# A change to a kernel

A Trainium2 kernel in raw Bass. Each change is traced through the code before it is run; then its result is given, and at the end why.

## The inputs

From the reference program:

~~~python
D_MODEL = 1024
BATCH = 1
SEQ = 512
DEPTH = 1
DEC_BATCH = 8
DEC_SEQ = 4
PAST_LEN = 2048
PAGE_SIZE = 128
MIX_WIDTH = D_MODEL
GROUP_WIDTH = MIX_WIDTH // 4
CONV_W = 4
MOBA_HEADS = 4
MOBA_DH = GROUP_WIDTH // MOBA_HEADS
MOBA_BLOCK = 256
MOBA_TOPK = 3
MOBA_QBLOCK = 128
SSM_HEADS = 4
SSM_HEADDIM = GROUP_WIDTH // SSM_HEADS
SSM_GROUPS = 2
SSM_DSTATE = 128
SSM_CHUNK = 128
SSM_CONV_DIM = GROUP_WIDTH + 2 * SSM_GROUPS * SSM_DSTATE
HGRN_HEADS = 4
HGRN_DK = GROUP_WIDTH // HGRN_HEADS
HGRN_DV = GROUP_WIDTH // HGRN_HEADS
GDN_HEADS = 4
GDN_DK = GROUP_WIDTH // GDN_HEADS
GDN_DV = GROUP_WIDTH // GDN_HEADS
GDN_CONV_DIM = 3 * GROUP_WIDTH
LIN_CHUNK = 64
N_MEM = 256
X_HEADS = 4
X_DH = D_MODEL // X_HEADS
FFN_HIDDEN = -(-8 * D_MODEL // (3 * 256)) * 256
IN_COLS = sum(IN_SIZES)
kernel_name = 'hybrid_moba_ssd_hgrn2_gdn_decoder_step'
~~~

The reference program's inputs, by name, type and shape:

~~~text
x_prompt: float32 [1, 512, 1024]
x_sample: float32 [8, 4, 1024]
mem_prompt: float32 [1, 256, 1024]
cache_moba_k: float32 [1, 160, 128, 4, 64]
cache_moba_v: float32 [1, 160, 128, 4, 64]
page_table: int32 [8, 16]
cache_mem_k: float32 [1, 8, 256, 4, 256]
cache_mem_v: float32 [1, 8, 256, 4, 256]
state_ssm_conv: float32 [1, 8, 3, 768]
state_ssm: float32 [1, 8, 4, 64, 128]
state_hgrn: float32 [1, 8, 4, 64, 64]
state_gdn_conv: float32 [1, 8, 3, 768]
state_gdn: float32 [1, 8, 4, 64, 64]
n_mix_pre: float32 [1, 1024]
n_mix_post: float32 [1, 1024]
w_in: float32 [1, 1024, 3852]
w_out: float32 [1, 1024, 1024]
ssm_conv_w: float32 [1, 4, 768]
ssm_conv_b: float32 [1, 768]
ssm_dt_bias: float32 [1, 4]
ssm_a_log: float32 [1, 4]
ssm_d: float32 [1, 4]
ssm_norm: float32 [1, 256]
hgrn_lb_raw: float32 [1, 256]
hgrn_norm: float32 [1, 64]
gdn_conv_w: float32 [1, 4, 768]
gdn_a_log: float32 [1, 4]
gdn_dt_bias: float32 [1, 4]
gdn_norm: float32 [1, 64]
n_x_pre: float32 [1, 1024]
n_x_post: float32 [1, 1024]
mem_norm: float32 [1, 1024]
w_xq: float32 [1, 1024, 1024]
w_xkv: float32 [1, 1024, 2048]
w_xo: float32 [1, 1024, 1024]
n_f_pre: float32 [1, 1024]
n_f_post: float32 [1, 1024]
w_gu: float32 [1, 1024, 5632]
w_down: float32 [1, 2816, 1024]
~~~

## The kernel

This version passes the check below. Parts that the changes do not touch are left out, as marked.

~~~python
from contextlib import ExitStack
import concourse.bass as bass
from concourse import mybir
F32 = mybir.dt.float32
F32R = mybir.dt.float32r
I32 = mybir.dt.int32
ALU = mybir.AluOpType
ACT = mybir.ActivationFunctionType
AXX = mybir.AxisListType.X
P = 128
D = 1024
KD = D // P
SEQ = 512
NB, TS = 8, 4
NS = NB * TS
T = SEQ + NS
HT = T // 2
# ... lines 18 to 38 left out
TILES = [(i * P, P, 7) for i in range(SEQ // P)] + [(SEQ, NS, 2)]
NT = len(TILES)
R_MIXPRE, R_MIXPOST, R_XPRE, R_XPOST, R_MEM, R_FPRE, R_FPOST = [8 * i for i in range(7)]
R_SCW, R_GCW, R_SCB, R_SNORM, R_HNORM, R_GNORM, R_SD = 56, 80, 104, 110, 112, 113, 114
NROWS = 116
def build(nc, a, o):
# ... lines 45 to 48 left out
    def S(name):
        if name not in sems:
            sems[name] = ctx.enter_context(nc.semaphore(name))
        return sems[name]
    with ctx:
        def sb(name, shape, dt=F32):
            return ctx.enter_context(nc.sbuf_tensor(name, shape, dt))
# ... lines 56 to 58 left out
        XT = sb("XT", [P, KD, T])
        XN, XN_R = sb2("XN", [P, KD * T])
        OM, OM_R = sb2("OM", [P, KD, T])
        PROJ, PROJ_R = sb2("PROJ", [P, NPROJ * T])
        NW, NH, WSZ = 3, 3, 8 * P
# ... lines 64 to 70 left out
        SM = sb("SM", [P, 400])
        PTAB = sb("PTAB", [1, P], I32)
        PS = [ctx.enter_context(nc.psum_tensor(f"PS{i}", [P, 2, 512], F32)) for i in range(4)]
        def bank(i):
            return PS[i // 2][:, i % 2, :]
        def pair(i):
            return PS[i][:, :, 0:HT]
# ... lines 78 to 99 left out
        xn = XN[:, :].rearrange("p (c t) -> p c t", t=T)
        c = Carver(CN)
        ident = c(P)
        ones = c(P)
# ... lines 104 to 113 left out
        eps = c(1)
        root_tmp = c(1)
        prm = SM[:, 0:NROWS]
        sm = Carver(SM, NROWS)
        head4 = sm(8)
        def par(r):
            return prm[:, r:r + 1]
# ... lines 121 to 123 left out
        win = a["w_in"][0]
        first = {}
# ... lines 126 to 167 left out
        def split_hi(s, upto, end=None):
            for n in range(parts_made["hi"], min(upto, len(chunks) if end is None else end)):
                _, nk, ncol, _, _ = chunks[n]
                s.wait_ge(S(f"weights_in{n % NW}"), 16 * (n // NW + 1))
                if n in ring_at and ring_at[n] >= NH:
                    before = ring[ring_at[n] - NH]
                    s.wait_ge(S(chunks[before][3]), chunks[before][4])
                nc.scalar.activation(hi_lo(n)[0], raw_chunk(n), ACT.Copy)\
                    .then_inc(S("weights_hi"), 1)
                parts_made["hi"] = n + 1
        def split_lo(g, upto):
            for n in range(parts_made["lo"], min(upto, len(chunks))):
                _, nk, ncol, _, _ = chunks[n]
                g.wait_ge(S("weights_hi"), n + 1)
                nc.gpsimd.tensor_tensor(hi_lo(n)[1], raw_chunk(n), hi_lo(n)[0].bitcast(F32), ALU.subtract).then_inc(S("weights_split"), 1)
# ... lines 183 to 191 left out
        def mm(out, lhsT, rhs, start, stop):
            return nc.tensor.matmul(out, lhsT, rhs, start=start, stop=stop, skip_group_check=True)
        def tr(out, in_, k):
            return nc.tensor.transpose(out, in_, ident[0:k, 0:k])
# ... lines 196 to 198 left out
        def link(ins, e="v"):
            links[e] += 1
            ins.then_inc(S(chain_name[e]), 1)
            chain_eng[e].wait_ge(S(chain_name[e]), links[e])
        def after(eng, name):
            eng.wait_ge(S("stage_ended"), 3 * (STAGES.index(name) + 1))
        V, A, G = nc.vector, nc.scalar, nc.gpsimd
        cumtok = sm(NT, 8)
        tok_ms = sm(NT)
        rsq = sb("RSQ", [P, T])
        mp_dist = rsq[:, 0:SEQ]
        UPS = sb("UPS", [P, 12 * NB * 7])
        ups = UPS[:, :].rearrange("p (c b w) -> p c b w", c=12, b=NB)
# ... lines 212 to 215 left out
        x_tok = carve(PROJ, 0, 4, D)
        xs_tok = carve(PROJ, 4 * D, D)
        rows_in = carve(PROJ, 5 * D, P)
        cs_tok = carve(PROJ, 6 * D, 2, 768)
# ... lines 220 to 342 left out
        def load_pages(eng, quarters):
            early = {}
            for n in quarters:
# ... lines 346 to 355 left out
                else:
                    after(eng, "win")
# ... lines 358 to 361 left out
        JOBS = ((0, 0, 2, "s"), (1, 0, 4, "s"), (0, 1, 3, "s"), (1, 1, 5, "s"), (2, 0, 6, "s"), (3, 0, 7, "s"), (4, 0, 0, "s"),
                (2, 1, 1, "v"), (3, 1, 2, "s"), (4, 1, 4, "v"))
        def jobs_of(e):
            return [n for n, job in enumerate(JOBS) if job[3] == e]
        def result_sync(sp):
            for n, (i, hf, _, e) in enumerate(JOBS):
                sp.wait_ge(S("turned_out_" + e), (1 if e == "s" else 10) + jobs_of(e).index(n) + 1)
                dst = o["y_p"][0, i * P:(i + 1) * P, :] if i < 4 else o["y_s"].rearrange("b t d -> (b t) d")
                sp.dma_start(dst[:, hf * 512:(hf + 1) * 512], y_tok[0:TILES[i][1], i, hf * 512:(hf + 1) * 512]).then_inc(S("y_stored"), 16)
            sp.wait_ge(S("y_stored"), 16 * len(JOBS))
        @block.sync
        def _(sp):
            def ld(dst, src, name):
                sp.dma_start(dst, src).then_inc(S(name), 16)
            for i in range(4):
                ld(x_tok[:, i, :], a["x_prompt"][0, i * P:(i + 1) * P, :], "x_in")
            ld(xs_tok[0:NS, :], a["x_sample"].rearrange("b t d -> (b t) d"), "x_in")
            for r, n in ((R_MIXPRE, "n_mix_pre"), (R_MIXPOST, "n_mix_post"), (R_XPRE, "n_x_pre"),
# ... lines 380 to 391 left out
            for i, c0 in enumerate((COL_DT, COL_B, COL_A)):
                if i == 0:
                    sp.wait_ge(S("consts"), 1)
                ld(w_small[:, :, 32 * i:32 * i + H], win.rearrange("(k p) n -> p k n", p=P)[:, :, c0:c0 + H], "params_in")
            load_chunks(sp, 0, first["wkv"])
            sp.wait_ge(S("kv_out"), NT)
# ... lines 398 to 403 left out
            sp.wait_ge(S("pages_in"), 16)
            load_pages(sp, [n for n in range(NPG) if issuer(n) == "sync"])
            sp.dma_start(s_h0, a["state_ssm"][0].rearrange("b (c e) q n -> (e q) b c n", e=2)).then_inc(S("state_in"), 16)
            load_pages(sp, [n for n in range(NPG, 64) if issuer(n) == "sync"])
            after(sp, "ssm")
            sp.wait_ge(S("ssm_states_out"), 32)
            sp.dma_start(t_s0, a["state_hgrn"][0].rearrange("b (c e) k v -> (e k) b c v", e=2)).then_inc(S("state_in"), 16)
# ... lines 411 to 414 left out
            sp.wait_ge(S("g_inverted"), 1)
            sp.dma_start(t_s0, a["state_gdn"][0].rearrange("b (c e) k v -> (e k) b c v", e=2)).then_inc(S("state_in"), 16)
            load_chunks(sp, first["wkv"] + NW, first["wxo"] + NW)
            after(sp, "gdn")
            for n in range(16):
# ... lines 420 to 422 left out
                if n >= 4:
                    if n < 12:
                        sp.wait_ge(S("satt_turned"), 64 + 4 * (n - 3))
                    else:
                        sp.wait_ge(S("satt_pv"), 1 + n - 11)
# ... lines 428 to 434 left out
        def g_constants(g):
# ... lines 436 to 441 left out
            fill(ident, [[-1, P]], 0, 1, ALU.not_equal, 1.0).then_inc(S("consts"), 1)
# ... lines 443 to 479 left out
        def g_prompt_table(g):
            L = lambda ins: link(ins, "g")
            g.wait_ge(S("normed"), KD)
            L(G.iota(mp_dist.bitcast(I32), pattern=[[1, SEQ]], base=-384, channel_multiplier=-1))
            L(G.tensor_copy(mp_dist, mp_dist.bitcast(I32)))
            fill(mp_dist, [[-1, SEQ]], 384, 1, ALU.is_ge, NEG).then_inc(S("mp_table"), 1)
# ... lines 486 to 502 left out
        def tt(out, x, y, op):
            return V.tensor_tensor(out, x, y, op)
        def bc(ap, shape):
            return ap.to_broadcast(shape)
        nsq = carve(SC, 0, KD, T)
# ... lines 508 to 514 stand in the diff
        xn_lo = XN_R[:, :].rearrange("p (k t) -> p k t", t=T)
        tile_of = lambda b: (lambda k: b[:, k, :])
        proj_r = PROJ_R[:, :].rearrange("p (k t) -> p k t", t=T)
        sc_r = SC_R[:, 0:16 * T].rearrange("p (k t) -> p k t", t=T)
        xq_r = PROJ_R[:, 6 * D:6 * D + KD * T].rearrange("p (k t) -> p k t", t=T)
        INPUTS = {
            "win": (tile_of(xn), tile_of(sc_hi), tile_of(xn_lo)),
            "wkv": (None, lambda k: PROJ_R[:, 6 * D + k * MEM:6 * D + (k + 1) * MEM] if k < 5 else SC_R[:, 7360 + (k - 5) * MEM:7360 + (k - 4) * MEM],
# ... lines 523 to 529 left out
        def part_hi(s, name, k):
            x, hi, _ = INPUTS[name]
            if name in NORMED_BEFORE:
                s.wait_ge(S("normed"), NORMED_BEFORE[name] + k + 1)
            A.activation(hi(k), x(k), ACT.Copy).then_inc(S("part_hi"), 1)
        def part_lo(v, name, k):
            x, hi, lo = INPUTS[name]
            v.wait_ge(S("part_hi"), IN_BEFORE[name] + k + 1)
            tt(lo(k), x(k), hi(k).bitcast(F32), ALU.subtract).then_inc(S("part_lo"), 1)
        def parts_scalar(s, name):
            for k in range(KD):
                part_hi(s, name, k)
# ... lines 542 to 547 left out
        def halves(ap):
            return ap.rearrange("p (j t) -> p j t", j=2)
# ... lines 550 to 555 left out
        GAINS = ((R_MIXPOST, R_XPRE), (R_XPOST, R_FPRE), (R_FPOST, None))
# ... lines 557 to 564 left out
        def post_sum_tensor(pe, run, j):
            pe.wait_ge(S("norm_sq_v"), 4 + 2 * run + j + 1)
# ... lines 567 to 569 left out
            mm(bank(j)[:, 0:c_.stop - c_.start], ones, ysq[run][:, KD - 1, c_], False, True).then_inc(S("norm_sum"), 1)
        def pre_sum_tensor(pe, run, j):
            pe.wait_ge(S("pre_acc"), 2 * run + j + 1)
            mm(bank(j)[:, 0:HT], ones, nsq[:, 0, TOKENS[run][j]], True, True).then_inc(S("norm_sum"), 1)
        def y_gemm_tensor(pe, name, i0=0):
            run, n0 = RUN[name], first[name]
            for i in range(i0, KD - LAST):
# ... lines 577 to 579 left out
                for k in range(KD):
                    if i == 0 and k == 0:
                        pe.wait_ge(S("part_lo"), IN_BEFORE[name] + KD + 1)
# ... lines 583 to 597 left out
        def next_start_tensor(pe, run, mm_sem):
            name = NEXT[run]
            n0 = first[name]
            for j in range(2):
                for i in range(LAST):
                    wh, wl = weights(pe, n0 + i)
                    for k in range(KD):
                        if i == 0:
                            pe.wait_ge(S("part_lo"), IN_BEFORE[name] + KD * j + k + 1)
                        last = tile_mm(pe, half_bank(name, i, j, 1), name, wh, wl, TOKENS[run][j], [k], 0, 0, KD - 1)
                        if j == 0 and i == 0 and k == 2:
                            post_sum_tensor(pe, run, 1)
                    if j == 1:
# ... lines 611 to 617 stand in the diff
                wh, wl = weights(pe, first["wxq"] + i)
                if i >= 4:
                    pe.wait_ge(S("gemm_out_v"), NPROJ // 2 + i - 3)
# ... lines 621 to 623 left out
        def wxq_vector(v):
            for i in range(KD):
                v.wait_ge(S("gemm_mm"), GEMM_MM["wxq"] + i + 1)
                tt(halves(xq[:, i, :]), pair((i + 1) % 4), halves(rsq[:, 0:T]), ALU.mult).then_inc(S("gemm_out_v"), 1)
        def wxq_scalar(s):
            split_hi(s, first["wxo"] + NH)
        def y_unit_scalar(name, i, j=None):
            run = RUN[name]
            if j is None:
                A.activation(halves(xn[:, i, :]), pair(i % 4), ACT.Copy)
                A.activation(halves(ysq[run][:, i, :]), pair(i % 4), ACT.Square).then_inc(S("gemm_out_s"), 1)
            else:
                if i < KD - 1:
                    A.activation(xn[:, i, TOKENS[run][j]], half_bank(name, i, j), ACT.Copy)
                A.activation(ysq[run][:, i, TOKENS[run][j]], half_bank(name, i, j), ACT.Square).then_inc(S("gemm_out_s"), 1)
# ... lines 639 to 645 stand in the diff
            s.wait_ge(S("residual"), 2 * KD * run + KD * j + k + 1)
            A.activation(INPUTS[NEXT[run]][1](k)[:, TOKENS[run][j]], XT[:, k, TOKENS[run][j]], ACT.Copy,
                         scale=par(GAINS[run][1] + k)).then_inc(S("part_hi"), 1)
        def x_square_scalar(run, j, k):
            A.activation(nsq[:, k, TOKENS[run][j]], XT[:, k, TOKENS[run][j]], ACT.Square).then_inc(S("norm_sq_s"), 1)
        def y_gemm_scalar(s, name):
            run, n0 = RUN[name], first[name]
            A.activation(root_tmp, eps, ACT.Sqrt)
# ... lines 654 to 679 left out
            split_hi(s, first[NEXT[run]] + 6)
        def y_sum_vector(v, run, i, c_):
            link(tt(ysq[run][:, 0, c_], ysq[run][:, 0, c_], ysq[run][:, i, c_], ALU.add))
        def x_lo_vector(v, run, j, k):
            _, hi, lo = INPUTS[NEXT[run]]
            v.wait_ge(S("part_hi"), IN_BEFORE[NEXT[run]] + KD * j + k + 1)
            V.scalar_tensor_tensor(lo(k)[:, TOKENS[run][j]], XT[:, k, TOKENS[run][j]], par(GAINS[run][1] + k),
# ... lines 687 to 693 stand in the diff
                if run == 2:
                    last.then_inc(S("residual"), 1)
                    continue
                link(last)
                tt(XT[:, k, c_], XT[:, k, c_], xn[:, k, c_], ALU.add).then_inc(S("residual"), 1)
# ... lines 699 to 703 left out
        def wout_start_tensor(pe):
# ... lines 705 to 710 left out
            for i in range(LAST):
                wh, wl = weights(pe, first["wout"] + i)
                for k in range(6):
                    if i == 0:
                        pe.wait_ge(S("part_lo"), IN_BEFORE["wout"] + k + 1)
# ... lines 716 to 720 left out
            for i in range(LAST):
                wh, wl = weights(pe, first["wout"] + i)
                for k in range(6, KD):
                    if i == 0:
                        pe.wait_ge(S("part_lo"), IN_BEFORE["wout"] + k + 1)
# ... lines 726 to 729 left out
        def wout_start_scalar(s):
            def root(k):
                s.wait_ge(S("tail_sum"), 4 + k)
                A.activation(halves(g_qg[:, k, :]), pair(3), ACT.Ln, bias=eps, scale=1.0 / DH).then_inc(S("tail_root"), 1)
                s.wait_ge(S("tail_root"), 6 + 2 * k)
                A.activation(g_qg[:, k, :], g_qg[:, k, :], ACT.Exp, scale=-0.5).then_inc(S("tail_root"), 1)
# ... lines 736 to 741 left out
            for k in range(6, KD):
                s.wait_ge(S("normed"), KD + k - 5)
                part_hi(s, "wout", k)
            s.wait_ge(S("states_out"), 64)
        def wout_start_vector(v):
# ... lines 747 to 753 left out
            for c_ in range(2):
                v.wait_ge(S("tail_root"), 7 + 2 * c_)
                tt(Y[:, c_, :], Y[:, c_, :], g_qg[:, c_, :], ALU.mult).then_inc(S("normed"), 1)
            for k in range(6, KD):
                part_lo(v, "wout", k)
        def y_gemm_vector(v, name):
# ... lines 760 to 762 left out
            def tile_sum(i, j):
                v.wait_ge(S("gemm_out_s"), units + i + 1 + LAST * j)
                last = tt(ysq[run][:, 0, TOKENS[run][j]], ysq[run][:, 0, TOKENS[run][j]], ysq[run][:, i, TOKENS[run][j]], ALU.add)
                if i == KD - 2:
                    last.then_inc(S("norm_sq_v"), 1)
# ... lines 768 to 777 left out
                elif k == 3:
                    tile_sum(KD - LAST + 1, 1)
            x_vector(v, run, 0, beside)
# ... lines 781 to 787 stand in the diff
                c_ = TOKENS[run][j]
                for k in range(1, KD):
                    v.wait_ge(S("norm_sq_s"), 2 * KD * run + KD * j + k + 1)
# ... lines 791 to 794 left out
        def wdn_tensor(pe):
            units = UNITS_BEFORE[2]
            for i in range(KD):
                if i >= 4:
                    pe.wait_ge(S("gemm_out_s"), units + i - 3)
                if i < KD - 1:
                    for part in range(3):
                        wh, wl = weights(pe, first["wdn"] + 3 * i + part)
                        for k in range(8 * part, min(8 * part + 8, KF)):
                            if i == 0:
                                pe.wait_ge(S("part_lo"), IN_BEFORE["wdn"] + k + 1)
# ... lines 806 to 831 left out
        def wdn_vector(v):
            for i in range(1, KD - 1):
# ... lines 834 to 836 left out
                else:
                    tt(ysq[2][:, 0, :], ysq[2][:, 0, :], ysq[2][:, i, :], ALU.add).then_inc(S("norm_sq_v"), 2)
# ... lines 839 to 841 left out
        def result_tensor(pe):
            def turn(n, what, first_):
                i, hf, b, _ = JOBS[n]
                t0, w, _ = TILES[i]
# ... lines 846 to 848 left out
            def normed_turned(n):
                i, hf, _, _ = JOBS[n]
                pe.wait_ge(S("residual"), 4 * KD + (0 if i < 2 else KD) + 4 * hf + 4)
                turn(n, xn, False).then_inc(S("turned"), 1)
            turn(0, XT, True)
            post_sum_tensor(pe, 2, 1)
            for n in range(1, 4):
# ... lines 856 to 866 stand in the diff
        def result_evac(eng, copy, name, n):
            i, hf, b, _ = JOBS[n]
            w = TILES[i][1]
            eng.wait_ge(S("turned"), 11 + n + 1)
            copy(y_tok[0:w, i, hf * 512:(hf + 1) * 512], bank(b)[0:w, :]).then_inc(S(name), 1)
        def result_scalar(s):
            for n in jobs_of("s"):
                result_evac(s, scopy, "turned_out_s", n)
# ... lines 875 to 877 left out
        def params_loads_scalar(s):
            def ld(dst, src):
                s.dma_start(dst, src).then_inc(S("params_in"), 16)
            for w in range(4):
                ld(rows_in[R_SCW + 6 * w:R_SCW + 6 * w + 6, :], a["ssm_conv_w"][0, w].rearrange("(k p) -> k p", p=P))
                ld(rows_in[R_GCW + 6 * w:R_GCW + 6 * w + 6, :], a["gdn_conv_w"][0, w].rearrange("(k p) -> k p", p=P))
            ld(rows_in[R_SCB:R_SCB + 6, :], a["ssm_conv_b"].rearrange("o (k p) -> (o k) p", p=P))
            ld(rows_in[R_SNORM:R_SNORM + 2, :], a["ssm_norm"].rearrange("o (k p) -> (o k) p", p=P))
            for i in range(2):
                ld(rows_in[R_HNORM:R_HNORM + 1, i * DH:(i + 1) * DH], a["hgrn_norm"])
# ... lines 888 to 893 stand in the diff
                dst = tok_sq[:, i, :] if w == P else tok_sq_s[0:NS, :]
# ... lines 895 to 919 stand in the diff
            for job in range(8):
                i, hf = divmod(job, 2)
                for k in range(4):
                    last = tr(bank(job)[:, k * P:(k + 1) * P], x_tok[:, i, (4 * hf + k) * P:(4 * hf + k + 1) * P], P)
                last.then_inc(S("turned"), 1)
            pe.wait_ge(S("turned_out_v"), 1)
            for k in range(8):
# ... lines 927 to 936 stand in the diff
                v.wait_ge(S("turned"), job + 1)
                if job < 8:
                    i, hf = divmod(job, 2)
                    last = V.tensor_copy(XT[:, 4 * hf:4 * hf + 4, i * P:(i + 1) * P], bank(job).rearrange("p (k t) -> p k t", t=P))
                else:
                    last = V.tensor_copy(XT[:, :, SEQ:T], bank(0)[:, 0:8 * NS].rearrange("p (k t) -> p k t", t=NS))
# ... lines 943 to 953 stand in the diff
        def small_lo(v):
            v.wait_ge(S("weights_and_rates"), 1)
            tt(w_small_lo, w_small, w_small_hi.bitcast(F32), ALU.subtract)
        def vcopy(o_, i_):
            return V.tensor_copy(o_, i_)
        def scopy(o_, i_):
            return A.activation(o_, i_, ACT.Copy)
# ... lines 961 to 967 left out
        PAIRS_LEFT = 18
        def win_pair(q):
            return q % 4 if q < PAIRS_LEFT else 2 + q % 2
# ... lines 971 to 977 stand in the diff
                               operand("win", k, slice(j * HT, (j + 1) * HT)), k == 0, k == KD - 1)
            last.then_inc(S("raw_mm"), 1)
            pe.wait_ge(S("consts"), 2)
            prompt = moba_prompt_tensor(pe)
            for q in range(NPROJ):
                wh, wl = weights(pe, first["win"] + q)
                if q == 3:
                    pe.wait_ge(S("raw_out_v"), 2)
                    pe.wait_ge(S("raw_out_s"), 1)
                if q >= 4:
                    pe.wait_ge(S("gemm_out_s" if q % 2 == 0 else "gemm_out_v"), (q - (4 if q < PAIRS_LEFT + 2 else 2)) // 2 + 1)
                steps = MP_BESIDE.get(q, 0)
                for k in range(KD):
                    if q == 0:
                        pe.wait_ge(S("part_lo"), k + 1)
                    for j in range(2):
                        last = tile_mm(pe, PS[win_pair(q)][:, j, 0:HT], "win", wh, wl, slice(j * HT, (j + 1) * HT), [k], 0, 0, KD - 1)
                    if steps and k in ((2, 5), (1, 3, 5))[steps - 2]:
                        next(prompt)
                last.then_inc(S("gemm_mm"), 1)
            assert next(prompt, None) is None
        def win_vector(v):
# ... lines 1000 to 1002 left out
            for q in range(NPROJ):
# ... lines 1004 to 1009 left out
                V.tensor_copy(halves(win_dst(i)), pair(win_pair(q))).then_inc(S("gemm_out_v"), 1)
# ... lines 1011 to 1018 left out
        def win_scalar(s):
            rows = rows_scalar(s)
            next(rows)
            def even(q):
                i, before = WIN_ORDER[q], WIN_ORDER[q - 2]
# ... lines 1024 to 1029 stand in the diff
                    next(rows, None)
                if q >= 2 and before in CONV_OF:
                    silu_scalar(s, CONV_OF[before])
                    silu_scalar(s, CONV_OF[before] + 1)
            prompt = moba_prompt_scalar(s)
            for q in range(NPROJ):
                split_hi(s, q + NH, first["wkv"])
                for _ in range(MP_BESIDE.get(q, 0)):
                    next(prompt)
                s.wait_ge(S("gemm_mm"), q + 1)
                if q % 2 == 0:
                    even(q)
                split_hi(s, q + NH + 1, first["wkv"])
            assert next(prompt, None) is None
# ... lines 1044 to 1132 left out
        def moba_prompt_scalar(s):
# ... lines 1134 to 1140 left out
            def copy_(j):
# ... lines 1142 to 1147 left out
                A.activation(mp_pt[:, j % 2, 0:nk], bank(2)[:, 0:nk], ACT.Copy).then_inc(S("att_pt"), 1)
# ... lines 1149 to 1152 left out
        def moba_sample_tensor(pe):
# ... lines 1154 to 1194 left out
            tr(bank(5)[0:NS, 0:P], ms_own, P).then_inc(S("satt_pt"), 1)
# ... lines 1196 to 1292 left out
        def moba_sample_scalar(s):
            s.wait_ge(S("satt_rows"), 1)
            scopy(ms_own, bank(7)[:, 0:NS]).then_inc(S("ms_scores_out"), 1)
            yield
            for j in range(66):
                if j < 64:
# ... lines 1299 to 1301 left out
                    scopy(ms_kt[j % 2], bank(5 + j % 2)).then_inc(S("keys_turned_s"), 1)
                if j >= 2 and (j - 2) % 16 == 15:
                    s.wait_ge(S("satt_scored"), j - 1)
                    q = (j - 2) // 16
                    scopy(ms_s[:, q * 512:(q + 1) * 512], bank(7)).then_inc(S("ms_scores_out"), 1)
# ... lines 1307 to 1317 left out
            for i in range(4):
                s.wait_ge(S("satt_pt"), i + 1)
                scopy(st_all[:, 4 * i:4 * i + 4, :], bank(5 + i % 2).rearrange("p (n k) -> p n k", k=P)).then_inc(S("satt_pt_out"), 1)
                yield
            s.wait_ge(S("satt_pt"), 5)
            scopy(ms_pown[0:NS, :], bank(5)[0:NS, 0:P]).then_inc(S("satt_pt_out"), 1)
# ... lines 1324 to 1326 left out
        def rows_vector(v):
# ... lines 1328 to 1336 left out
            v.wait_ge(S("weights_and_rates"), 2)
# ... lines 1338 to 1362 left out
        def rows_scalar(s):
            s.wait_ge(S("raw_mm"), 1)
            A.activation(halves(rows[:, 2, :]), PS[3][32:32 + H, :, 0:HT], ACT.Exp, scale=-1.0).then_inc(S("raw_out_s"), 1)
            A.activation(head4[0:H, 4:5], head4[0:H, 0:1], ACT.Exp)
            A.activation(head4[0:H, 6:7], head4[0:H, 2:3], ACT.Exp).then_inc(S("weights_and_rates"), 1)
            yield
            s.wait_ge(S("rows_abs"), 1)
            A.activation(rows_t[:, 0:2, :], rows_t[:, 0:2, :], ACT.Exp, scale=-1.0).then_inc(S("rows_exp"), 1)
# ... lines 1371 to 1492 left out
        def ssm_tensor(pe):
            def pre(i):
                t0, w, _ = TILES[i]
# ... lines 1496 to 1585 left out
        def ssm_vector(v):
            def prep_decays(i):
                t0, w, _ = TILES[i]
# ... lines 1589 to 1591 left out
            def prep_products(i):
                t0, w, _ = TILES[i]
# ... lines 1594 to 1753 left out
        def tail_tensor(pe, run, att, kd, qe, vT, kbg, N):
            gdn = kbg is not None
            def turn(i):
                t0, w, _ = TILES[i]
# ... lines 1758 to 2001 left out
        def hgrn_tensor(pe):
# ... lines 2003 to 2005 left out
            for j in range(8):
# ... lines 2007 to 2009 left out
                for n_, (i, w) in enumerate(H_JOBS[j]):
# ... lines 2011 to 2015 left out
                    for h in range(4 if w == P else 2):
                        t0 = lo + (2 * (i // 2) + h // 2) * P if w == P else lo
# ... lines 2018 to 2055 left out
        def gdn_vector(v):
# ... lines 2057 to 2085 left out
            def subtracted(x):
# ... lines 2087 to 2094 left out
                else:
# ... lines 2096 to 2099 left out
                    tt(gtile(g_N, i, w), gtile(g_N, i, w), b3(b_ + 1), ALU.subtract).then_inc(S("g_tn"), 1)
# ... lines 2101 to 2121 left out
        def gdn_scalar(s):
            hgrn_norm_scalar(s, 0)
            for i, (t0, w, _) in enumerate(TILES):
# ... lines 2125 to 2127 left out
                if i < 4:
                    s.wait_ge(S("rows_spread"), 4 + i + 1)
                    A.activation(half(g_logd[:, i // 2, :], i % 2), bank(3 + 4 * (i % 2))[:, 0:HT], ACT.Copy).then_inc(S("rows_spread_out"), 1)
# ... lines 2131 to 2134 left out
            for x, (j, i, w) in enumerate(G_SEQ):
                if j > 1:
                    s.wait_ge(S("g_p1_mm"), x + 1)
                    A.activation(gtile(g_p1.rearrange("p a b -> p (a b)"), x % 4, w), bank(x % 4)[0:w, 0:H * w].rearrange("p (h l) -> p h l", l=w),
                                 ACT.Copy).then_inc(S("g_p1"), 1)
# ... lines 2140 to 2147 left out
        def gdn_tensor(pe):
            for i, (t0, w, _) in enumerate(TILES):
# ... lines 2150 to 2166 left out
                dec_tensor(pe, b_ + 2, 3, t0, w, w).then_inc(S("g_mm"), 1)
# ... lines 2168 to 2224 left out
        def mem_hi_scalar(s):
            _, hi, _ = INPUTS["wkv"]
            for k in range(KD):
                s.wait_ge(S("mem_turned"), k // 2 + 1)
                A.activation(hi(k), mem_at(k), ACT.Copy, scale=par(R_MEM + k)).then_inc(S("part_hi"), 1)
        def mem_lo_vector(v, k):
            _, hi, lo = INPUTS["wkv"]
            v.wait_ge(S("part_hi"), IN_BEFORE["wkv"] + k // 2 * 2 + 2)
            V.scalar_tensor_tensor(lo(k), mem_at(k), par(R_MEM + k), hi(k).bitcast(F32), ALU.mult, ALU.subtract).then_inc(S("part_lo"), 1)
        def mem_tensor(pe):
            for n in range(8):
                for kh in range(2):
                    w = weights(pe, first["wkv"] + 2 * n + kh)
                    if n == 0:
                        pe.wait_ge(S("part_lo"), IN_BEFORE["wkv"] + 4 * kh + 4)
# ... lines 2240 to 2265 left out
        def mem_scalar(s):
            for c_ in range(16):
                n, kh = divmod(c_, 2)
                split_hi(s, first["wkv"] + c_ + NH)
                if kh:
                    for mt in range(2):
                        s.wait_ge(S("kvm_mm"), 2 * n + mt + 1)
                        A.activation(mkv[:, mt, n * 256:(n + 1) * 256], bank(MEM_BANKS[mt])[:, 0:256], ACT.Copy,
                                     scale=mem_rs[:, mt:mt + 1]).then_inc(S("kvm_out"), 1)
                yield
            split_hi(s, first["wout"] + NH)
            for q in range(4):
                mt, kq = divmod(q, 2)
                s.wait_ge(S("mem_turned"), 4 + q + 1)
                A.activation(mkt[:, 4 * kq:4 * kq + 4, mt * P:(mt + 1) * P],
                             bank(MEM_BANKS[q % 2]).rearrange("p (k t) -> p k t", t=P), ACT.Copy).then_inc(S("kvm_out"), 1)
# ... lines 2282 to 2321 left out
        def cross_prompt_vector(v):
# ... lines 2323 to 2330 left out
            def out_(h):
                v.wait_ge(S("att_pv"), 16 + h + 1)
                for ft in range(2):
                    V.tensor_copy(OM[:, 2 * h + ft, 0:SEQ], bank(4 + ft)).then_inc(S("att_out"), 1)
# ... lines 2335 to 2407 left out
        def out_hi_scalar(s, k):
            A.activation(xq_r[:, k, 0:SEQ], OM[:, k, 0:SEQ], ACT.Copy).then_inc(S("part_hi"), 1)
        def out_lo_vector(v, k):
            v.wait_ge(S("part_hi"), IN_BEFORE["wxo"] + k + 1)
            tt(OM_R[:, k, 0:SEQ], OM[:, k, 0:SEQ], xq_r[:, k, 0:SEQ].bitcast(F32), ALU.subtract).then_inc(S("part_lo"), 1)
        def cross_sample_vector(v):
# ... lines 2414 to 2429 left out
            V.tensor_copy(cx_o[:, 0, :].rearrange("p (j n) -> p j n", j=2), PS[1][:, :, :]).then_inc(S("satt_o"), 1)
            v.wait_ge(S("satt_pv"), 1 + NB + 1)
            sample = bank(0)[:, 0:KD * NS].rearrange("p (k t) -> p k t", t=NS)
            v.wait_ge(S("part_hi"), IN_BEFORE["wxo"] + KD + 1)
            tt(OM_R[:, :, SEQ:T], sample, xq_r[:, :, SEQ:T].bitcast(F32), ALU.subtract).then_inc(S("part_lo"), 1)
        def cross_sample_scalar(s):
            for q in range(0, 32, 2):
# ... lines 2437 to 2439 left out
                scopy(cx_kt[:, q % 4, :], bank(q % 4)).then_inc(S("keys_turned_s"), 1)
# ... lines 2441 to 2447 left out
            scopy(cx_o[:, 1, 512:1024], bank(6)).then_inc(S("satt_exp"), 1)
            s.wait_ge(S("satt_pv"), 1 + NB + 1)
            A.activation(xq_r[:, :, SEQ:T], bank(0)[:, 0:KD * NS].rearrange("p (k t) -> p k t", t=NS), ACT.Copy).then_inc(S("part_hi"), 1)
# ... lines 2451 to 2472 left out
        def ff_vector(v):
            for t in range(KF):
# ... lines 2475 to 2477 left out
                tt(halves(f_g[:, t % 2, :]), pair((2 * t + 1) % 4), halves(rsq[:, 0:T]), ALU.mult).then_inc(S("ff_out"), 1)
# ... lines 2479 to 2481 left out
                tt(halves(hT[:, t, :]), pair((2 * t + 2) % 4), halves(rsq[:, 0:T]), ALU.mult).then_inc(S("ff_out"), 1)
# ... lines 2483 to 2486 left out
        def stage(eng, name, *work):
            n = STAGES.index(name)
            if n:
                eng.wait_ge(S("stage_ended"), 3 * n)
            for f in work:
                f()
            eng.drain().then_inc(S("stage_ended"), 1)
# ... lines 2494 to 2502 left out
                next(steps[lane])
            for lane in "mpun":
                assert next(steps[lane], None) is None
# ... lines 2506 to 2512 stand in the diff
                  lambda: wout_start_tensor(pe),
                  lambda: y_gemm_tensor(pe, "wout", LAST),
                  lambda: wxq_tensor(pe))
            stage(pe, "cross_prompt", lambda: cross_prompt_tensor(pe))
            stage(pe, "cross_sample", lambda: cross_sample_tensor(pe))
            stage(pe, "wxo",
                  lambda: y_gemm_tensor(pe, "wxo"),
                  lambda: ff_tensor(pe))
            stage(pe, "wdn", lambda: wdn_tensor(pe), lambda: result_tensor(pe))
# ... lines 2522 to 2529 stand in the diff
            stage(v, "wout",
                  lambda: wout_start_vector(v),
                  lambda: y_gemm_vector(v, "wout"),
                  lambda: wxq_vector(v))
            stage(v, "cross_prompt", lambda: cross_prompt_vector(v))
            stage(v, "cross_sample", lambda: cross_sample_vector(v))
            stage(v, "wxo",
                  lambda: v.wait_ge(S("mem_kv_out"), 64),
                  lambda: y_gemm_vector(v, "wxo"),
                  lambda: ff_vector(v))
            stage(v, "wdn", lambda: wdn_vector(v))
# ... lines 2541 to 2548 stand in the diff
                  lambda: wout_start_scalar(s),
                  lambda: y_gemm_scalar(s, "wout"),
                  lambda: wxq_scalar(s))
            stage(s, "cross_prompt", lambda: cross_prompt_scalar(s))
            stage(s, "cross_sample", lambda: cross_sample_scalar(s))
            stage(s, "wxo",
# ... lines 2555 to 2634 left out
~~~

## The check

Each version is built for the chip and then run in the instruction-level simulator with its race detector on. The run must end, and the outputs must be finite and agree with the reference within bounds. A version can fail by a data race, a semaphore race, a deadlock, NaN or inf, wrong values, a read of memory that it has not written, or a refusal by the build. The simulator fills memory that was never written with NaN and refuses most reads of bytes that still belong to an earlier tile.

## Change 1, to the kernel above

~~~diff
--- before.py
+++ after.py
@@ -508,7 +508,6 @@
         ysq = (nsq, nsq, OM)
         tok_sq = carve(SC, 0, 4, D)
         tok_sq_s = OM[:, 2:4, :].rearrange("p k t -> p (k t)")[:, 0:D]
-        tok_diag = OM[:, 0, :]
         IN_BEFORE = {"win": 0, "wkv": KD, "wout": 2 * KD, "wxq": 3 * KD, "wxo": 5 * KD, "wgu": 6 * KD + 1, "wdn": 8 * KD + 1}
         NORMED_BEFORE = {"win": 0}
         sc_hi = SC_R[:, KD * T:2 * KD * T].rearrange("p (k t) -> p k t", t=T)
@@ -611,7 +610,7 @@
                         last.then_inc(S(mm_sem), 1)
                         if i > 0:
                             pre_sum_tensor(pe, run, i - 1)
-            pe.wait_ge(S("norm_root"), 1 + 4 * run + 4)
+            pe.wait_ge(S("norm_root"), 4 + 4 * run + 4)
         def wxq_tensor(pe):
             next_start_tensor(pe, 0, "gemm_mm")
             for i in range(LAST, KD):
@@ -639,7 +638,7 @@
                 if i == KD - 1:
                     A.activation(xn[:, i, TOKENS[run][j]], half_bank(name, i, j), ACT.Copy)
         def root_half_scalar(s, run, step, j):
-            s.wait_ge(S("norm_sum"), 1 + 4 * run + step)
+            s.wait_ge(S("norm_sum"), 9 + 4 * run + step)
             c_ = TOKENS[run][j]
             A.activation(rsq[:, c_], bank(j)[:, 0:c_.stop - c_.start], ACT.Sqrt, bias=eps, scale=1.0 / D).then_inc(S("norm_root"), 1)
         def x_hi_scalar(s, run, j, k):
@@ -687,7 +686,7 @@
                                    hi(k)[:, TOKENS[run][j]].bitcast(F32), ALU.mult, ALU.subtract).then_inc(S("part_lo"), 1)
         def x_vector(v, run, j, beside):
             c_ = TOKENS[run][j]
-            v.wait_ge(S("norm_root"), 1 + 4 * run + j + 1)
+            v.wait_ge(S("norm_root"), 4 + 4 * run + j + 1)
             link(V.reciprocal(rsq[:, c_], rsq[:, c_]))
             for k in range(KD):
                 last = V.scalar_tensor_tensor(xn[:, k, c_], xn[:, k, c_], par(GAINS[run][0] + k), rsq[:, c_], ALU.mult, ALU.mult)
@@ -781,7 +780,7 @@
             x_vector(v, run, 1, lambda k: None)
             pre_sum_vector(v, run)
             for j in range(2):
-                v.wait_ge(S("norm_root"), 1 + 4 * run + 2 + j + 1)
+                v.wait_ge(S("norm_root"), 4 + 4 * run + 2 + j + 1)
                 link(V.reciprocal(rsq[:, TOKENS[run][j]], rsq[:, TOKENS[run][j]]))
         def pre_sum_vector(v, run):
             for j in range(2):
@@ -856,11 +855,11 @@
                 turn(n, XT, True)
             for n in range(4):
                 normed_turned(n)
-            pe.wait_ge(S("norm_root"), 1 + 8 + 2)
+            pe.wait_ge(S("norm_root"), 4 + 8 + 2)
             for n in range(4, 8):
                 turn(n, XT, True)
             for n in range(8, 10):
-                pe.wait_ge(S("turned_out_s"), 1 + n - 7)
+                pe.wait_ge(S("turned_out_s"), 2 + n - 7)
                 turn(n, XT, True)
             for n in range(4, 10):
                 normed_turned(n)
@@ -888,6 +887,7 @@
                 ld(rows_in[R_GNORM:R_GNORM + 1, i * DH:(i + 1) * DH], a["gdn_norm"])
         def token_squares_scalar(s):
             s.wait_ge(S("consts"), 1)
+            A.activation(root_tmp, eps, ACT.Sqrt)
             s.wait_ge(S("x_in"), 80)
             for i, (_, w, _) in enumerate(TILES):
                 src = x_tok[:, i, :] if w == P else xs_tok[0:NS, :]
@@ -895,25 +895,51 @@
                 last = A.activation(dst, src, ACT.Square, accum_out=tok_ms[0:w, i:i + 1])
             link(last, "s")
             A.activation(tok_ms, tok_ms, ACT.Sqrt, bias=eps, scale=1.0 / D).then_inc(S("norm_root"), 1)
-        def diagonal_vector(v):
+        def roots_vector(v):
             v.wait_ge(S("norm_root"), 1)
-            link(V.reciprocal(tok_ms, tok_ms))
-            for i, (t0, w, _) in enumerate(TILES):
-                last = V.tensor_scalar(tok_diag[0:w, t0:t0 + w], ident[0:w, 0:w], tok_ms[0:w, i:i + 1], None, ALU.mult)
-            last.then_inc(S("norm_sq_v"), 4)
-        def root_spread_tensor(pe):
-            pe.wait_ge(S("norm_sq_v"), 4)
-            for t0, t1, rows_ in ((0, P, P), (P, 2 * P, P), (2 * P, HT, P), (HT, 3 * P, P), (3 * P, SEQ, P), (SEQ, T, NS)):
-                j = t0 // HT
-                last = mm(PS[1][:, j, t0 - j * HT:t1 - j * HT], ones[0:rows_, :], tok_diag[0:rows_, t0:t1], True, True)
+            V.reciprocal(tok_ms, tok_ms).then_inc(S("norm_sq_v"), 2)
+            v.wait_ge(S("norm_sq_v"), 2)
+            v.wait_ge(S("turned"), 9)
+            for i in (1, 3):
+                V.tensor_scalar(x_tok[:, i, :], x_tok[:, i, :], tok_ms[:, i:i + 1], None, ALU.mult).then_inc(S("norm_sq_v"), 1)
+        def roots_scalar(s):
+            s.wait_ge(S("norm_sq_v"), 2)
+            s.wait_ge(S("turned"), 9)
+            A.activation(xs_tok[0:NS, :], xs_tok[0:NS, :], ACT.Copy, scale=tok_ms[0:NS, 4:5]).then_inc(S("norm_root"), 1)
+            for i in (0, 2):
+                A.activation(x_tok[:, i, :], x_tok[:, i, :], ACT.Copy, scale=tok_ms[:, i:i + 1]).then_inc(S("norm_root"), 1)
+        NORMED_BANKS = 5
+        def normed_samples_tensor(pe):
+            pe.wait_ge(S("norm_root"), 2)
+            for k in range(KD):
+                last = tr(bank(6)[:, k * NS:(k + 1) * NS], xs_tok[0:NS, k * P:(k + 1) * P], NS)
             last.then_inc(S("norm_sum"), 1)
-        def scale_vector(v):
+        def normed_tensor(pe, k):
+            if k == 0:
+                pe.wait_ge(S("norm_root"), 4)
+                pe.wait_ge(S("norm_sq_v"), 4)
+            if k >= NORMED_BANKS:
+                pe.wait_ge(S("part_lo"), k - NORMED_BANKS + 1)
+            for i in range(4):
+                last = tr(bank(k % NORMED_BANKS)[:, i * P:(i + 1) * P], x_tok[:, i, k * P:(k + 1) * P], P)
+            last.then_inc(S("norm_sum"), 1)
+        def win_samples_vector(v):
             v.wait_ge(S("norm_sum"), 1)
+            tt(xn[:, :, SEQ:T], bank(6)[:, 0:KD * NS].rearrange("p (k t) -> p k t", t=NS),
+               prm[:, R_MIXPRE:R_MIXPRE + KD].unsqueeze(2).to_broadcast((P, KD, NS)), ALU.mult).then_inc(S("normed"), KD)
+        def win_parts_scalar(s, k):
+            if k == 0:
+                s.wait_ge(S("normed"), KD)
+                A.activation(sc_hi[:, :, SEQ:T], xn[:, :, SEQ:T], ACT.Copy).then_inc(S("turned_out_s"), 1)
+            s.wait_ge(S("norm_sum"), k + 2)
+            A.activation(sc_hi[:, k, 0:SEQ], bank(k % NORMED_BANKS)[:, 0:SEQ], ACT.Copy, scale=par(R_MIXPRE + k)).then_inc(S("part_hi"), 1)
+        def win_parts_vector(v):
+            v.wait_ge(S("turned_out_s"), 1)
+            tt(xn_lo[:, :, SEQ:T], xn[:, :, SEQ:T], sc_hi[:, :, SEQ:T].bitcast(F32), ALU.subtract).then_inc(S("turned_out_v"), 1)
             for k in range(KD):
-                V.scalar_tensor_tensor(halves(xn[:, k, :]), halves(XT[:, k, :]), par(R_MIXPRE + k), pair(1), ALU.mult, ALU.mult).then_inc(S("normed"), 1)
-                if k:
-                    part_lo(v, "win", k - 1)
-            part_lo(v, "win", KD - 1)
+                v.wait_ge(S("part_hi"), k + 1)
+                V.scalar_tensor_tensor(xn_lo[:, k, 0:SEQ], bank(k % NORMED_BANKS)[:, 0:SEQ], par(R_MIXPRE + k),
+                                       sc_hi[:, k, 0:SEQ].bitcast(F32), ALU.mult, ALU.subtract).then_inc(S("part_lo"), 1)
         def inputs_tensor(pe):
             pe.wait_ge(S("consts"), 1)
             pe.wait_ge(S("x_in"), 80)
@@ -927,10 +953,11 @@
                 last = tr(bank(0)[:, k * NS:(k + 1) * NS], xs_tok[0:NS, k * P:(k + 1) * P], NS)
             last.then_inc(S("turned"), 1)
         def params_tensor(pe):
+            pe.wait_ge(S("turned_out_v"), 9)
             pe.wait_ge(S("params_in"), 16 * 34)
-            tr(bank(5)[:, 0:NROWS], rows_in[0:NROWS, :], NROWS).then_inc(S("turned"), 1)
+            tr(bank(7)[:, 0:NROWS], rows_in[0:NROWS, :], NROWS).then_inc(S("turned"), 1)
             for i in range(12):
-                last = tr(bank(4)[:, i * 24:(i + 1) * 24], cs_tok[0:24, i // 6, (i % 6) * P:(i % 6 + 1) * P], 24)
+                last = tr(bank(5)[:, i * 24:(i + 1) * 24], cs_tok[0:24, i // 6, (i % 6) * P:(i % 6 + 1) * P], 24)
             last.then_inc(S("turned"), 1)
         def inputs_evac(v):
             for job in range(9):
@@ -943,11 +970,11 @@
                 last.then_inc(S("turned_out_v"), 1)
         def params_vector(v):
             v.wait_ge(S("turned"), 10)
-            V.tensor_copy(prm, bank(5)[:, 0:NROWS]).then_inc(S("turned_out_v"), 1)
+            V.tensor_copy(prm, bank(7)[:, 0:NROWS]).then_inc(S("turned_out_v"), 1)
             v.wait_ge(S("turned_out_v"), 10)
         def params_scalar(s):
             s.wait_ge(S("turned"), 11)
-            scopy(ups[:, :, :, 0:3], bank(4)[:, 0:288].rearrange("p (c b w) -> p c b w", b=NB, w=3)).then_inc(S("turned_out_s"), 1)
+            scopy(ups[:, :, :, 0:3], bank(5)[:, 0:288].rearrange("p (c b w) -> p c b w", b=NB, w=3)).then_inc(S("turned_out_s"), 1)
         def small_hi(s):
             s.wait_ge(S("params_in"), 16 * 34)
             A.activation(w_small_hi, w_small, ACT.Copy).then_inc(S("weights_and_rates"), 1)
@@ -971,7 +998,15 @@
         def win_dst(i):
             return rawc[:, CONV_OF[i] % 4, :] if i in CONV_OF else proj[:, i, :]
         def win_tensor(pe):
+            for k in range(NORMED_BANKS):
+                normed_tensor(pe, k)
+            pe.wait_ge(S("normed"), KD)
+            pe.wait_ge(S("turned_out_v"), 11)
+            pe.wait_ge(S("turned_out_s"), 2)
+            pe.wait_ge(S("weights_and_rates"), 1)
             for k in range(KD):
+                if k + NORMED_BANKS < KD:
+                    normed_tensor(pe, k + NORMED_BANKS)
                 pe.wait_ge(S("part_lo"), k + 1)
                 for j in range(2):
                     last = mm3(PS[3][0:RW, j, 0:HT], (w_small_hi[:, k, :], w_small_lo[:, k, :]),
@@ -1024,6 +1059,7 @@
                 if CONV_OF.get(i, 0) >= 4:
                     s.wait_ge(S("conv"), CONV_OF[i] - 3)
                 A.activation(halves(win_dst(i)), pair(win_pair(q)), ACT.Silu if i in GATES else ACT.Copy).then_inc(S("gemm_out_s"), 1)
+                split_hi(s, q + NH + 1, first["wkv"])
                 if q >= 2 and before in GATES:
                     odd_gate_scalar(s, q - 1)
                 if q in (2, 6):
@@ -2506,7 +2542,7 @@
         @block.tensor
         def _(pe):
             stage(pe, "inputs", lambda: inputs_tensor(pe))
-            stage(pe, "win", lambda: root_spread_tensor(pe), lambda: params_tensor(pe), lambda: win_tensor(pe))
+            stage(pe, "win", lambda: params_tensor(pe), lambda: normed_samples_tensor(pe), lambda: win_tensor(pe))
             stage(pe, "ssm", lambda: lanes(mixer_lane(pe, ssm_tensor(pe), hgrn_tensor(pe)), moba_sample_tensor(pe), unit_tensor(pe), ssm_norm_tensor(pe)))
             stage(pe, "gdn", lambda: gdn_tensor(pe), lambda: gdn_lanes(gdn_tail_tensor(pe), mem_tensor(pe)))
             stage(pe, "wout",
@@ -2522,8 +2558,8 @@
         @block.vector
         def _(v):
             stage(v, "inputs", lambda: inputs_evac(v))
-            stage(v, "win", lambda: diagonal_vector(v), lambda: params_vector(v), lambda: small_lo(v),
-                  lambda: scale_vector(v),
+            stage(v, "win", lambda: roots_vector(v), lambda: params_vector(v), lambda: win_samples_vector(v),
+                  lambda: small_lo(v), lambda: win_parts_vector(v),
                   lambda: win_vector(v))
             stage(v, "ssm", lambda: lanes(mixer_lane(v, ssm_vector(v), hgrn_vector(v)), moba_sample_vector(v), unit_vector(v), ssm_norm_vector(v)))
             stage(v, "gdn", lambda: gdn_vector(v), lambda: gdn_lanes(gdn_tail_vector(v), mem_vector(v)))
@@ -2541,8 +2577,9 @@
         @block.scalar
         def _(s):
             stage(s, "inputs", lambda: params_loads_scalar(s), lambda: token_squares_scalar(s))
-            stage(s, "win", lambda: small_hi(s), lambda: params_scalar(s), lambda: split_hi(s, 1),
-                  lambda: parts_scalar(s, "win"), lambda: split_hi(s, NH), lambda: win_scalar(s))
+            stage(s, "win", lambda: roots_scalar(s), lambda: small_hi(s),
+                  lambda: [win_parts_scalar(s, k) for k in range(4)], lambda: split_hi(s, 1), lambda: params_scalar(s),
+                  lambda: [win_parts_scalar(s, k) for k in range(4, KD)], lambda: split_hi(s, NH), lambda: win_scalar(s))
             stage(s, "ssm", lambda: lanes(mixer_lane(s, ssm_scalar(s), hgrn_scalar(s)), moba_sample_scalar(s), unit_scalar(s), ssm_norm_scalar(s)))
             stage(s, "gdn", lambda: gdn_scalar(s), lambda: gdn_lanes(iter(range(11)), mem_scalar(s)))
             stage(s, "wout",
~~~

### Trace

1. The hunks in order.
- `tok_diag` (in OM) is removed.
- `norm_root` offsets go from 1 to 4 in `next_start_tensor`, `x_vector`, the pre-norm reciprocal and `result_tensor`. The `norm_sum` offset goes from 1 to 9 in `root_half_scalar`.
- `result_tensor`: the `turned_out_s` offset goes from 1 to 2 for n = 8, 9.
- `token_squares_scalar`: an extra Sqrt into `root_tmp`.
- The diagonal, spread and scale functions are replaced by `roots_*`, `normed_*` and `win_*`. These touch x_tok, xs_tok, tok_ms, banks 0-4 and 6, xn/xn_lo, sc_hi, and the semaphores norm_sq_v, norm_root, norm_sum, normed, part_hi, part_lo, turned_out_s and turned_out_v.
- `params_tensor/vector/scalar`: banks 5 and 4 become 7 and 5, with a new wait `turned_out_v` 9.
- `win_tensor`: a prologue of five transposes and four waits, with three transposes interleaved later.
- `even`: an extra `split_hi`.
- The stage lists are reordered.

2. Do the moved offsets match the increments? `norm_root`: one from the Sqrt of tok_ms, one for xs_tok, two for i in (0, 2), so 4; the new offset is 4. `norm_sum`: one from the samples plus eight from `normed_tensor`, so 9; the new offset is 9. `norm_sq_v`: 2 from the reciprocal plus two for i in (1, 3), so 4; `post_sum_tensor` still waits 4+2*run+j+1, which fits. `normed`: one increment of KD, equal to the former eight singles, so `KD + k - 5` in `wout_start_scalar` still fits. part_hi and part_lo each get 8 in win, as IN_BEFORE expects.

3. `turned_out_v` and `turned_out_s`. Before the change the vector count ahead of the result was nine from `inputs_evac` plus one from `params_vector`, so 10; the scalar count was one from `params_scalar`. Now `win_parts_vector` ends its sample subtraction with `.then_inc(S("turned_out_v"), 1)`, making 11, and `win_parts_scalar` at k == 0 has `.then_inc(S("turned_out_s"), 1)`, making 2 with `params_scalar`. `win_tensor` waits for 11 and 2, in agreement. `result_tensor` was moved to `2 + n - 7`. Which other waits use these names? `result_sync` has `sp.wait_ge(S("turned_out_" + e), (1 if e == "s" else 10) + jobs_of(e).index(n) + 1)`, and no hunk touches it.

4. That wait run by hand. Scalar jobs are n = 0,1,2,3,4,5,6,8; vector jobs are 7 and 9. For n = 0 the wait is turned_out_s >= 1+0+1 = 2. That count is reached in win, by the hi parts of the samples and the params copy. The evacuation that writes `y_tok[0:128, 0, 0:512]` in `result_scalar` raises it from 2 to 3. So the store of job 0 does not wait for its producer. For n = 1 the wait is 3, met by job 0's copy, while the DMA reads job 1's columns. For n = 8 the index is 7, the wait is 9, and its own copy gives 10. For n = 7 the vector wait is 10+0+1 = 11, already met in win; its copy gives 12. For n = 9 the wait is 12 and its copy gives 13. Every store is released one evacuation early.

5. Could something else order them? `result_sync` has no other wait before each `sp.dma_start`; the call site is in left-out lines, and could carry a stage wait, but the evacuations belong to the last stage "wdn". The per-job wait was the producer's own count before, and waiting for job n-1 orders nothing about job n. Queue order does not help: the writer is ScalarE or VectorE and the reader a DMA issued from SP, and the Trainium skill's overview says engines run in parallel and synchronize only through semaphores. A load of y_tok bytes is thus unordered with the copy that writes them.

6. Does something fail earlier, in win? Deadlock first. PE does params (`turned_out_v` 9 is met in stage inputs), then samples: norm_root 2 needs `roots_scalar`, which needs norm_sq_v 2 and turned 9, all earlier. Transposes k = 0..4 need norm_root 4 and norm_sq_v 4. PE then waits normed 8, which `win_samples_vector` gives after norm_sum 1 and params. turned_out_v 11 needs turned_out_s 1, which scalar gives after normed 8. turned_out_s 2 needs `params_scalar` after scalar parts 0..3 (norm_sum 2..5; PE has made 6). No cycle. Scalar k = 5 needs norm_sum 7, from `normed_tensor(5)` after part_lo 1; k = 7 needs 9 after part_lo 3. These advance.

7. PSUM sharing in win. Bank 0 is overwritten at k = 5 after part_lo 1; the vector read followed part_hi 1, so both readers are finished. PE's raw sums use PS[3], banks 6 and 7: the bank 6 reader is closed by normed 8, the bank 7 reader by turned_out_v 10. Bank 5, read by `params_scalar`, is closed by turned_out_s 2 before q = 2 uses pair 2. Scalar and vector on one bank are sequenced by part_hi. Pair 0 at q = 0 follows part_lo 8. Each vector instruction here has one PSUM tensor input, which is legal.

8. SBUF in win. xn_lo and xn share bytes: `sc_hi` samples read xn before `xn_lo` overwrites it, ordered by turned_out_s 1. par(R_MIXPRE+k) on scalar follows normed 8, which follows the params copy on vector and its wait of 10. x_tok scaling follows turned 9, after PE's raw transposes. w_small_lo precedes part_lo 1 on the vector queue, and the prologue waits weights_and_rates 1 for w_small_hi. tok_sq spans 0..4096 of SC while sc_hi starts at KD*T = 4352, so they are disjoint. The eps fill is in left-out lines; its order against consts 1 cannot be read here.

9. The added `split_hi(s, q + NH + 1, ...)` in `even` covers chunks through q+NH, whose ring predecessor is chunk q. gemm_mm q+1 has already been waited for. It only moves the later identical call forward.

10. Weighing: the win rewrite appears ordered, and its counts were carried through everywhere printed except `result_sync`. There each y store is released one count early, on every schedule, so the race detector should report SP's DMA read of y_tok against the scalar or vector copy. Wrong values could follow from the same fault, but the unordered access is met first. The forecast is a data race.

Verdict before the run: it fails with a data race (chance of passing: 4 in 100).

### Result

The version read memory that it had not written, or went out of bounds.

~~~text
RuntimeError: Attempt to read data for sbuf tensor PROJ (id: 11) accessed memory that's potentially conflicting with
  - PROJ_parts_51 (line 58, 
~~~

## Trying a fix

Steps 3 and 4 found this fault: the bases 1 and 10 in `result_sync` release each `y_tok` store one evacuation early. The cut message names a read of `PROJ` against `PROJ_parts_51`; `y_tok` likely lies there. The bases must be 2 and 11.

~~~diff
--- before.py
+++ after.py
@@ -366,5 +366,5 @@
         def result_sync(sp):
             for n, (i, hf, _, e) in enumerate(JOBS):
-                sp.wait_ge(S("turned_out_" + e), (1 if e == "s" else 10) + jobs_of(e).index(n) + 1)
+                sp.wait_ge(S("turned_out_" + e), (2 if e == "s" else 11) + jobs_of(e).index(n) + 1)
                 dst = o["y_p"][0, i * P:(i + 1) * P, :] if i < 4 else o["y_s"].rearrange("b t d -> (b t) d")
                 sp.dma_start(dst[:, hf * 512:(hf + 1) * 512], y_tok[0:TILES[i][1], i, hf * 512:(hf + 1) * 512]).then_inc(S("y_stored"), 16)
~~~

With bases 2 and 11, job 0 waits for scalar count 3 and job 7 for vector count 12, the counts their own copies give. The last waits, 10 and 13, equal the final totals, so the stores add no wait that cannot be met. The other printed offsets agree. What remains is a hidden wait on a renumbered semaphore, or another overlap in `PROJ` in left-out lines. Chance of passing: 88 in 100.

The patched version passed the check.

The run confirms that bases 2 and 11 end the refusal and that the rest of the change passes as built; the patched version was not run on a chip. It does not show where `y_tok` lies: the cause guessed at a left-out line there. The patch cures the fault by restoring each store's wait on its own copy. It gives up no part of the change, and no other printed offset needs mending.

## Why change 1 failed

A count orders a reader behind a writer only if it cannot be reached without the writer's own increment or another increment that is ordered after the write. Before the change the bases 1 and 10 in `result_sync` equalled the increments made ahead of the result, so each store waited for its own copy. The change raised those totals, and the bases had to rise with them. A chip would be harmed too: the Trainium skill's overview says engines synchronize only through semaphores, so the DMA could send stale bytes (not run).

The trace in hindsight. Steps 4 and 5 reached the faulty line and its counts, but step 10 named the wrong failure. It said "the race detector should report SP's DMA read of y_tok against the scalar or vector copy" and that "the unordered access is met first". It assumed, without testing, that the detector speaks before the ownership check.

Step 4 already held the contrary: job 0's count of 2 is "reached in win", so the store may run before the copy has written anything. The stated check refuses "most reads of bytes that still belong to an earlier tile", and the kernel appears to keep two views of one space, `PROJ, PROJ_R = sb2("PROJ", [P, NPROJ * T])`, with `xq_r` a view of the second; the body of `sb2` is in left-out lines. If `y_tok` lies in such reused bytes, as is likely, a read ahead of its write made this refusal the better forecast. The counts of steps 2, 3 and 4 hold, and the patched version passed with that one line mended.

To carry over. When a change adds an increment to a semaphore that is reused later, recount every wait on it, including names built by concatenation such as `"turned_out_" + e`. If the wait is met before the producer writes reused bytes, weigh an ownership refusal ahead of a race report.
